# A change to a kernel

A Trainium2 kernel in raw Bass. Each change is traced through the code before it is run; then its result is given, and at the end why.

## The inputs

From the reference program:

~~~python
D_MODEL = 1024
BATCH = 1
SEQ = 256
DEPTH = 2
CHUNK = 64
N_MIXERS = 2
N_SSM_LAYERS = (DEPTH + N_MIXERS - 1) // N_MIXERS
N_ATTN_LAYERS = DEPTH // N_MIXERS
SSM_GROUP = 16
SSM_GROUPS = D_MODEL // SSM_GROUP
SSM_STATE = 64
DT_MIN = 1e-3
DT_MAX = 1e-1
DIFF_HEAD_DIM = 64
DIFF_HEADS = D_MODEL // (2 * DIFF_HEAD_DIM)
V_HEAD_DIM = 2 * DIFF_HEAD_DIM
ROPE_THETA = 10000.0
Q_BLOCK = 128
N_EXPERT_GROUPS = 4
EXPERTS_PER_GROUP = 8
TOP_K = 2
D_EXPERT = D_MODEL // 4
EPS = 1e-6
kernel_name = "hybrid_s5_diffattn_hiermoe_stream"
_drawn_inputs = setup_inputs
def setup_inputs(seed: int = 0) -> dict:
    key = jax.random.key(seed)
    ks = jax.random.split(key, 32)
    f32 = jnp.float32
    def nrm(k, shape, scale):
        return jax.random.normal(k, shape, f32) * scale
    NA, NB, L = N_SSM_LAYERS, N_ATTN_LAYERS, DEPTH
    G, P, HG = SSM_GROUPS, SSM_STATE, SSM_GROUP
    NG, NE, F = N_EXPERT_GROUPS, EXPERTS_PER_GROUP, D_EXPERT
    D = D_MODEL
    n_idx = jnp.arange(P, dtype=f32)
    return {
        'x': nrm(ks[0], (BATCH, SEQ, D), 1.0),
        'norm_mix_g': 1.0 + nrm(ks[1], (L, D), 0.02),
        'norm_ffn_g': 1.0 + nrm(ks[2], (L, D), 0.02),
        'final_norm_g': 1.0 + nrm(ks[3], (D,), 0.02),
        'ssm_w_in': nrm(ks[4], (NA, D, D), D ** -0.5),
        'ssm_lam_re': -0.5 + nrm(ks[5], (NA, G, P), 0.01),
        'ssm_lam_im': math.pi * n_idx + nrm(ks[6], (NA, G, P), 0.01),
        'ssm_log_dt': jax.random.uniform(ks[7], (NA, G), f32, math.log(DT_MIN), math.log(DT_MAX)),
        'ssm_b_re': nrm(ks[8], (NA, G, P, HG), (0.5 / HG) ** 0.5),
        'ssm_b_im': nrm(ks[9], (NA, G, P, HG), (0.5 / HG) ** 0.5),
        'ssm_c_re': nrm(ks[10], (NA, G, HG, P), (0.5 / P) ** 0.5),
        'ssm_c_im': nrm(ks[11], (NA, G, HG, P), (0.5 / P) ** 0.5),
        'ssm_d': nrm(ks[12], (NA, D), 1.0),
        'ssm_w_glu': nrm(ks[13], (NA, D, 2 * D), D ** -0.5),
        'attn_w_qkv': nrm(ks[14], (NB, D, 3 * D), D ** -0.5),
        'attn_lambda_q1': nrm(ks[15], (NB, DIFF_HEAD_DIM), 0.1),
        'attn_lambda_k1': nrm(ks[16], (NB, DIFF_HEAD_DIM), 0.1),
        'attn_lambda_q2': nrm(ks[17], (NB, DIFF_HEAD_DIM), 0.1),
        'attn_lambda_k2': nrm(ks[18], (NB, DIFF_HEAD_DIM), 0.1),
        'attn_subln_g': 1.0 + nrm(ks[19], (NB, V_HEAD_DIM), 0.02),
        'attn_w_o': nrm(ks[20], (NB, D, D), D ** -0.5),
        'moe_w_router_group': nrm(ks[21], (L, D, NG), D ** -0.5),
        'moe_b_router_group': nrm(ks[22], (L, NG), 0.01),
        'moe_w_router_expert': nrm(ks[23], (L, D, NG, NE), D ** -0.5),
        'moe_b_router_expert': nrm(ks[24], (L, NG, NE), 0.01),
        'moe_w_gate': nrm(ks[25], (L, NG, NE, D, F), D ** -0.5),
        'moe_w_up': nrm(ks[26], (L, NG, NE, D, F), D ** -0.5),
        'moe_w_down': nrm(ks[27], (L, NG, NE, F, D), F ** -0.5),
    }
def setup_inputs(seed=0):
    import zlib
    import numpy as np
    out = dict(_drawn_inputs(seed))
    spreads = {}
    factors = {'final_norm_g': 3.013, 'ssm_lam_re': 8.0, 'attn_subln_g': 3.108}
    for name, (base, spread) in spreads.items():
        noise = np.random.default_rng([zlib.crc32(name.encode()), seed]).standard_normal(out[name].shape)
        drawn = base * np.exp(spread * noise) if base else spread * noise
        out[name] = __import__('jax').numpy.asarray(drawn.astype(out[name].dtype))
    for name, factor in factors.items():
        out[name] = (out[name] * factor).astype(out[name].dtype)
    return out
~~~

## The kernel

This version passes the check below. Parts that the changes do not touch are left out, as marked.

~~~python
import math
from contextlib import ExitStack
import numpy as np
import concourse.bass as bass
from concourse import mybir
F32 = mybir.dt.float32
I32 = mybir.dt.int32
BF16 = mybir.dt.bfloat16
ALU = mybir.AluOpType
ACT = mybir.ActivationFunctionType
AX = mybir.AxisListType
P = 128
D = 1024
T = 256
TT = T // P
KD = D // P
# ... lines 17 to 22 left out
SEG = 8
# ... lines 24 to 27 left out
E = NG * NE
QE = 4
NQ = E // QE
SLOTS = 32
# ... lines 32 to 42 stand in the diff
C_BEFORE = C_ID + P
C_ONES = C_BEFORE + P // 2
C_MINUS = C_ONES + P // 2
C_SLOT = C_MINUS + P // 2
C_SKIP = C_SLOT + T + SLOTS
C_ROPE = C_SKIP + PC
C_STEP = C_ROPE + TT * 4 * 32
C_UPTO = C_STEP + NQ * 7
C_TURN = C_UPTO + 9 * 8
# ... lines 52 to 65 stand in the diff
    c = np.zeros((P, C_N), np.float32)
    i = np.arange(P)
    c[:, C_ID:C_ID + P] = np.eye(P)
    ones = np.full((P, P), 0x3F80, np.uint16)
# ... lines 70 to 78 left out
    for tt in range(TT):
        c[:, C_ROPE + 128 * tt:C_ROPE + 128 * (tt + 1)] = rope[tt]
    c[:, C_STEP:C_STEP + NQ * 7] = np.tile(SLOTS * np.arange(1, 8), NQ)
# ... lines 82 to 84 left out
def spread(ap, axis, n):
    a = ap.unsqueeze(axis)
    shape = list(a.shape)
    shape[axis] = n
    return a.to_broadcast(shape)
def build(nc, a, out):
    with ExitStack() as ctx:
# ... lines 92 to 94 left out
        def sem(name):
            return ctx.enter_context(nc.semaphore(name))
        ring = sb("ring", [P, UNITS, UNIT])
        x = sb("x", [P, TT, D])
        xr = sb("xr", [P, TT, KD, P])
        hT = sb("hT", [P, KD, T])
        gains = sb("gains", [P, 2, D])
# ... lines 102 to 104 left out
        small = sb("small", [P, 64])
        cum = [sb(f"cum{l}", [P, 17], I32) for l in range(2)]
        work = sb("work", [P, 18560])
        ps = ctx.enter_context(nc.psum_tensor("ps", [P, 8, 512], F32))
        ident = con[:, C_ID:C_ID + P]
        before = con[:, C_BEFORE:C_ONES].bitcast(BF16)
        ones = con[:, C_ONES:C_MINUS].bitcast(BF16)
        minus = con[:, C_MINUS:C_SLOT].bitcast(BF16)
        def part(off, n):
            return work[:, off:off + n]
        Fw = part(0, 4096).rearrange("p (r c) -> p r c", r=PAIRS)
        W2 = part(4096, 8192).rearrange("p (i r c) -> p i r c", i=2, r=PAIRS)
        X = part(12288, 64 * M).rearrange("p (i l r h) -> p i l r h", i=2, l=SEG, r=PAIRS)
# ... lines 118 to 134 left out
        bb1 = xr[:, 1, :, :].rearrange("p k q -> p (k q)")
# ... lines 136 to 150 left out
        t3 = xr[:, 0, 0:4, :].rearrange("p k q -> p (k q)")
        t4 = xr[:, 0, 4:8, :].rearrange("p k q -> p (k q)")
        scanP, scanQ = (hT[:, 4 * n:4 * n + 4, :].rearrange("p k t -> p (k t)") for n in range(2))
        powers_ps = ps[:, 6, 0:480].rearrange("p (i j r) -> p i j r", i=3, j=5)
        second_ps = ps[:, 7, :]
        lam_ps = ps[:, 3, 0:128].rearrange("p (n r) -> p n r", n=4)
        sig = part(2048, 1024).rearrange("p (n c) -> p n c", n=2)
# ... lines 158 to 166 stand in the diff
        sel = part(o, 128).bitcast(BF16).rearrange("p (a s) -> p a s", a=TT)
        o += 128
        scw = part(o, 256).rearrange("p (a s) -> p a s", a=TT)
# ... lines 170 to 176 left out
        o += 512
        lowest = part(o, 1024)
        o += 1024
# ... lines 180 to 185 stand in the diff
        o += 1024
        lg = part(o, 72).rearrange("p (a n) -> p a n", a=TT)
        o += 72
# ... lines 189 to 196 left out
        items = part(o, 2 * ITEMS + NQ).bitcast(I32)
        o += 2 * ITEMS + NQ
# ... lines 199 to 207 left out
        at = part(9216, 512)
# ... lines 209 to 214 left out
        Pb = xr[:].rearrange("p a k q -> p a (k q)").rearrange("p b (i n) -> p b i n", i=2)
        atT = gains[:, 0, :].rearrange("p (b n) -> p b n", b=2)
# ... lines 217 to 219 left out
        s_d = sem("d_in")
        s_con, s_x, s_lam, s_bc, s_router, s_gain0, s_gains, s_gain, s_att = (
            sem(n) for n in ("con_in", "x_in", "lam_in", "bc_in", "router_in", "gain0_in", "gains_in", "gain_in", "att_in"))
        landed = [sem(f"landed{u}") for u in range(SLOTN)]
        out_done = sem("out_done")
# ... lines 225 to 230 stand in the diff
        lam_ready, lam_psum, c_psum, c_ready = (sem(n) for n in ("lam_ready", "lam_psum", "c_psum", "c_ready"))
        cleared, half_clear, rest_clear, warm = sem("cleared"), sem("half_clear"), sem("rest_clear"), sem("warm")
        u_done, u4_ready, u4_late = sem("u_done"), sem("u4_ready"), sem("u4_late")
        w1_ready, w1_first, w2_ready, w1_turned, w1T_ready = (
            sem(n) for n in ("w1_ready", "w1_first", "w2_ready", "w1_turned", "w1T_ready"))
        part_ready = sem("part_ready")
        k_done, k_ready, f_ready, v_done = (sem(n) for n in ("k_done", "k_ready", "f_ready", "v_done"))
        v_kept_x, v_kept_late = sem("v_kept_x"), sem("v_kept_late")
        bbar_ready, block_b, pow_ready = sem("bbar_ready"), sem("block_b"), sem("pow_ready")
        state = sem("state")
        y_done, gelu_ready, g_turned, g_ready = (sem(n) for n in ("y_done", "gelu_ready", "g_turned", "g_ready"))
        glu_done, sig_ready, glu_prod = sem("glu_done"), sem("sig_ready"), sem("glu_prod")
        logits_done, gate_sub, gate_exp, mask_ready, pos_done, cum_ready = (
            sem(n) for n in ("logits_done", "gate_sub", "gate_exp", "mask_ready", "pos_done", "cum_ready"))
        sel_ready, scw_ready, gathered, xg_ready = (sem(n) for n in ("sel_ready", "scw_ready", "gathered", "xg_ready"))
        gate_done, gu_done, sil_ready, hid_ready, turned = (
# ... lines 247 to 253 stand in the diff
        scores_done, peak_ready, exp_ready, att_ready, att_turned, attT_ready, av_done = (
            sem(n) for n in ("scores_done", "peak_ready", "exp_ready", "att_ready", "att_turned", "attT_ready", "av_done"))
        osq, ovar, oroot, o_ready, o_turned, oT_ready, wo_done = (
            sem(n) for n in ("osq", "ovar", "oroot", "o_ready", "o_turned", "oT_ready", "wo_done"))
        final_ready = sem("final_ready")
        places = [ring[:, u, :] for u in range(UNITS)] + [part(10208, UNIT), part(10208 + UNIT, UNIT), part(6112, UNIT)]
# ... lines 260 to 265 stand in the diff
        def slot_of(i):
            return plan[i][0]
        def landing(i):
            slot, _, count = plan[i]
            return landed[slot], count
        def unit(l, q, j):
            return 56 * l + 6 * q + j
        total_S = [ps[:, 2 * tt:2 * tt + 2, :].rearrange("p b n -> p (b n)") for tt in range(TT)]
        MOST = 2 * MAXPASS * NQ
        def passes_of(eng, l, q):
            return (eng.value_load(cum[l][0:1, q + NQ:q + NQ + 1], min_val=0, max_val=MOST),
                    eng.value_load(cum[l][0:1, q:q + 1], min_val=1, max_val=MAXPASS))
        def passes_through(eng, l, q=NQ - 1):
            return eng.value_load(cum[l][0:1, NQ + q + 1:NQ + q + 2], min_val=1, max_val=MOST)
        def first_item(eng, l):
            return 0 if l == 0 else eng.value_load(cum[0][0:1, 2 * NQ:2 * NQ + 1], min_val=1, max_val=MOST) + 1
        def stack(copy, b, n):
# ... lines 283 to 285 left out
            return copy(dst, ups[32 * quad:32 * quad + 32, :, :, :, SB - 1 - j])
        def inputs_kept(copy, o, b):
            src = ps[:, 2 * (o % 2) + b, :].rearrange("p (r i l h) -> p i l r h", r=4, i=2, l=SEG)
# ... lines 289 to 295 left out
        def _(sp):
            for tt in range(TT):
                sp.dma_start(x[:, tt, :], a["x"][0, tt * P:(tt + 1) * P, :]).then_inc(s_x, 16)
            sp.dma_start(con[:], a["con"]).then_inc(s_con, 16)
            def columns(i, w, c0, kp):
                u = i if i < UNITS else slot_of(i)
                src = w.rearrange("(p k) n -> p k n" if kp else "(k p) n -> p k n", k=KD)
                sp.dma_start(win[u], src[:, :, c0:c0 + 512]).then_inc(landed[u], 16)
            columns(0, a["ssm_w_in"][0], 0, False)
            for i, n in enumerate(("re", "im")):
                sp.dma_start(Bn[:, i, :, :], a["ssm_b_" + n][0].rearrange("(r g) p h -> (g p) r h", g=2)).then_inc(s_bc, 16)
                sp.dma_start(Cn[:, i, :, :], a["ssm_c_" + n][0].rearrange("(c g) h p -> (g h) c p", g=8)).then_inc(s_bc, 16)
            columns(1, a["ssm_w_in"][0], 512, False)
            for i, g in ((1, a["norm_ffn_g"][0]), (2, a["norm_mix_g"][1]), (3, a["norm_ffn_g"][1])):
                sp.dma_start(gq[:, i, :], g.rearrange("(k q) -> q k" if i == 2 else "(q k) -> q k", k=KD)).then_inc(s_gains, 16)
            for l in range(2):
                sp.dma_start(wr[:, l, :, 0:NG], a["moe_w_router_group"][l].rearrange("(p k) n -> p k n", k=KD)).then_inc(s_router, 16)
                sp.dma_start(wr[:, l, :, NG:], a["moe_w_router_expert"][l].rearrange("(p k) g e -> p k (g e)", k=KD)).then_inc(s_router, 16)
                sp.dma_start(rb[:, l, 0:NG], a["moe_b_router_group"][l].partition_broadcast(P)).then_inc(s_router, 16)
                sp.dma_start(rb[:, l, NG:], a["moe_b_router_expert"][l].rearrange("g e -> (g e)").partition_broadcast(P)).then_inc(s_router, 16)
            def whole(l, q, j):
                i = unit(l, q, j)
                here, _ = landing(i)
                name = ("moe_w_gate", "moe_w_up", "moe_w_down")[j // 2]
# ... lines 320 to 328 stand in the diff
                u = GLU_AT[half][c]
                src = a["ssm_w_glu"][0].rearrange("(k p) n -> p k n", k=KD)
                c0 = 1024 * half + 512 * c
                sp.dma_start(win[u], src[:, :, c0:c0 + 512]).then_inc(landed[u], 16)
            sp.wait_ge(u_done, 4)
            glu(0, 0)
            sp.wait_ge(u_done, 8)
            glu(1, 0)
            sp.wait_ge(v_done, 8)
            glu(0, 1)
            glu(1, 1)
            sp.wait_ge(k_done, 4)
            sp.wait_ge(w2_ready, 4)
            sp.wait_ge(y_done, 4)
            whole(0, 0, 0)
            whole(0, 0, 1)
            sp.wait_ge(g_turned, 4)
            whole(0, 0, 2)
            whole(0, 0, 3)
            sp.wait_ge(glu_done, 3)
            whole(0, 0, 4)
            whole(0, 0, 5)
            sp.wait_ge(glu_done, 4)
            whole(0, 1, 0)
            whole(0, 1, 1)
            through = {}
            def freed(i):
                slot, last, _ = plan[i]
# ... lines 357 to 362 stand in the diff
                    if c < 6:
                        sp.wait_ge(qkv_done, 7 + c)
                    else:
                        sp.wait_ge(wo_done, c - 3)
                    return
                at = last if last < 6 * NQ else last - 6 * NQ - 8
                l, q, j = int(last > 6 * NQ), at // 6, at % 6
                if (l, q) not in through:
                    sp.wait_ge(cum_ready, l + 1)
                    through[l, q] = passes_through(sp, l, q)
                if j < 2:
                    sp.wait_ge(gate_done, through[l, q])
                elif j < 4:
                    sp.wait_ge(gu_done, through[l, q])
                else:
                    sp.wait_ge(down_done, through[l, q] * 2 + 1)
            for i in range(8, 6 * NQ):
                freed(i)
                whole(0, i // 6, i % 6)
            for c in range(8):
                freed(unit(0, NQ, c))
                if c < 6:
                    columns(unit(0, NQ, c), a["attn_w_qkv"][0], 512 * c, False)
                else:
                    columns(unit(0, NQ, c), a["attn_w_o"][0], 512 * (c - 6), False)
            sp.wait_ge(x_new, 2)
            sp.dma_start(gains[:, 1, :], a["final_norm_g"].partition_broadcast(P)).then_inc(s_gain, 16)
            for i in range(6 * NQ):
                freed(unit(1, 0, i))
                if i == 8:
                    sp.wait_ge(wo_done, 4)
                whole(1, i // 6, i % 6)
            for tt in range(TT):
                sp.wait_ge(final_ready, tt + 1)
                sp.dma_start(out[0, tt * P:(tt + 1) * P, :], xr[:, tt, :, :].rearrange("p k q -> p (k q)")).then_inc(out_done, 16)
            sp.wait_ge(out_done, 32)
        @block.gpsimd
        def _(pool):
# ... lines 401 to 412 left out
            pool.wait_ge(hT_psum, 1)
# ... lines 414 to 439 left out
        def _(act):
            def dma(dst, src, s):
                act.dma_start(dst, src).then_inc(s, 16)
# ... lines 443 to 449 stand in the diff
                               accum_out=small[:, 8 + tt:9 + tt]).then_inc(squares, 1)
            def keep_turned(i, banks):
                for b in range(2):
                    if i == 0:
                        act.wait_ge(hT_psum, b + 1)
                    for k in (2 * b, 2 * b + 1):
                        ins = act.activation(hT[:, k, :], ps[:, banks + b, 256 * (k % 2):256 * (k % 2) + 256], ACT.Copy,
                                             scale=gq[:, i, k:k + 1])
# ... lines 458 to 474 stand in the diff
            def root_tile(i, tt):
                act.wait_ge(var_ready, VARS[i] + tt)
                act.activation(small[:, 12 + tt:13 + tt], small[:, 10 + tt:11 + tt], ACT.Sqrt).then_inc(root_ready, 1)
            def keep_tile(i, tt):
                act.wait_ge(hT_psum, TURNED[i] + tt)
                for k in range(4):
                    ins = act.activation(hT[:, k, tt * P:(tt + 1) * P], ps[:, TURN_AT[i][tt], P * k:P * k + P], ACT.Copy,
                                         scale=gq[:, i, k:k + 1])
                ins.then_inc(hT_ready, 1)
            act.wait_ge(warm, 1)
            act.activation(small[:, 40:41], small[:, 41:42], ACT.Sqrt)
# ... lines 486 to 488 left out
            act.wait_ge(var_ready, 1)
            act.activation(small[:, 12:14], small[:, 10:12], ACT.Sqrt).then_inc(root_ready, 1)
            act.wait_ge(s_lam, 48)
# ... lines 492 to 498 stand in the diff
            act.activation(lam[:, 6, :], lam[:, 6, :], ACT.Sin).then_inc(sin_ready, 1)
            for n in range(4):
                ins = act.activation(part(8192 + 1024 * n, 1024), con[:, 0:1024], ACT.Copy, scale=0.0)
            ins.then_inc(rest_clear, 1)
            act.wait_ge(c_psum, 1)
            for i in range(2):
                act.copy(Cc[:, i, :, :].rearrange("p r c -> p (r c)"), ps[:, 4 + i, :]).then_inc(c_ready, 1)
# ... lines 506 to 511 left out
            def stack_by(b, ns):
                act.wait_ge(u_done, 2 * b + 2)
                for n in ns:
                    stack(act.copy, b, n).then_inc(u4_ready, 1)
            act.wait_ge(normed, 2)
# ... lines 517 to 519 left out
            for i in range(2):
                for g in range(2):
                    h = slice(64 * g, 64 * g + 64)
                    act.copy(BB[i][h, :, 16 * g:16 * g + 16], Bb[h, i, :, :]).then_inc(block_b, 1)
            def first(o):
# ... lines 525 to 528 left out
                for i in range(2):
                    act.copy(W1[o % 2][:, i, :, 0, :], BB[i][:, OCT * o:OCT * o + OCT, :]).then_inc(w1_first, 1)
# ... lines 531 to 537 left out
            def keep_x(o):
                for b in range(2):
                    act.wait_ge(v_done, 2 * o + b + 1)
                    inputs_kept(act.copy, o, b).then_inc(v_kept_late, 1)
            def own(half):
                act.wait_ge(k_ready, half + 1)
                if half == 0:
                    act.wait_ge(cleared, 6)
                for j in range(SB):
                    for r in range(4):
                        kps = ps[32 * r:32 * r + 32, 6 + half, :].rearrange("p (q n) -> p q n", q=KD // 2)
                        dst = Fw[32 * j:32 * j + 32, 16 * half:16 * half + 16, :].rearrange("p (q a) n -> p q a n", a=4)
                        act.copy(dst[:, :, r, 32 * (3 - j):P], kps[:, :, 0:32 * (j + 1)]).then_inc(f_ready, 1)
# ... lines 551 to 607 left out
            def moe(l):
                act.activation(small[:, 40:41], small[:, 41:42], ACT.Exp)
                banks = [(tt, b) for tt in range(TT) for b in range(2)]
                def keep_part(i, done, counter, n):
                    tt, b = banks[n]
                    act.wait_ge(done, 4 * l + n + 1)
                    act.copy(parts[i][:, tt, 4 * b:4 * b + 4, :].rearrange("p k q -> p (k q)"), ps[:, BACK[tt][b], :]).then_inc(counter, 1)
# ... lines 615 to 627 left out
                act.copy(xg[:, 4:8, :].rearrange("p k s -> p (k s)"), ps[:, 5, :]).then_inc(xg_ready, 1)
                for q in range(NQ):
                    n0, passes = passes_of(act, l, q)
                    with act.Fori(0, passes) as p:
# ... lines 632 to 636 left out
                        act.wait_ge(scat1, n + 1)
                        act.copy(turned_both, ps[:, 7, :]).then_inc(back_ready, 1)
                        act.wait_ge(gathered, 2 * n + 2 * l + 4)
                        act.copy(xg[:, 4:8, :].rearrange("p k s -> p (k s)"), ps[:, 5, :]).then_inc(xg_ready, 1)
                        act.wait_ge(down_done, 2 * n + 3)
                        act.copy(yy[:, 512:1024], ps[:, 7, :]).then_inc(y1_ready, 1)
# ... lines 643 to 650 left out
            def keep_v(tt):
                for c in range(4, 6):
                    act.wait_ge(qkv_done, 6 * tt + c + 1)
                    act.copy(vv[:, tt, 512 * c - 2048:512 * c - 1536], ps[:, c if tt == 0 else c % 2, :]).then_inc(v_kept, 1)
# ... lines 655 to 658 left out
            def soft(g):
                b, _, heads, sbank, _, _, _ = groups[g]
# ... lines 661 to 671 left out
            def keep_att(g):
# ... lines 673 to 675 left out
                act.copy(atT[:, g % 2, :], ps[:, groups[g][4], :]).then_inc(attT_ready, 1)
            def keep_o(g):
# ... lines 678 to 682 left out
                act.copy(dst, ps[:, groups[g][5], 0:512 if g < 2 else 256]).then_inc(osq, 1)
            def root_o(n):
                c0, c1 = (0, 8) if n == 0 else (8 + 2 * n - 2, 8 + 2 * n)
                act.wait_ge(ovar, n + 1)
                act.activation(oroots[:, c0:c1], ovars[:, c0:c1], ACT.Sqrt).then_inc(oroot, 1)
            def keep_oT(n):
                act.wait_ge(o_turned, n + 1)
                if n < 2:
                    dst, src = oT[:, 4 * n:4 * n + 4, 0:P], ps[:, 5 - n, :]
                else:
                    dst, src = oT[:, 2 * n - 4:2 * n - 2, P:2 * P], ps[:, 4, 0:2 * P]
                act.copy(dst, src.rearrange("p (h t) -> p h t", t=P)).then_inc(oT_ready, 1)
# ... lines 695 to 725 left out
            root_tile(3, 0)
# ... lines 727 to 732 left out
            keep_tile(3, 0)
            square_tile(1, 8)
            root_tile(3, 1)
            keep_tile(3, 1)
            total = moe(1)
            norm(4, total + 1)
        @block.vector
        def _(dve):
# ... lines 741 to 745 left out
            TTo, TS, STT, RED = dve.tensor_tensor, dve.tensor_scalar, dve.scalar_tensor_tensor, dve.tensor_reduce
            def norm(i):
                dve.wait_ge(squares, 2 * i + 2)
# ... lines 749 to 763 stand in the diff
                for b in (2, 3):
                    dve.wait_ge(hT_psum, TURNED[i] if i else b + 1)
                    TTo(hT[:, 2 * b:2 * b + 2, :], ps[:, banks + b, :].rearrange("p (k t) -> p k t", k=2),
                        spread(gq[:, i, 2 * b:2 * b + 2], 2, 256), ALU.mult).then_inc(hT_late, 1)
            def var_tile(i, tt):
                dve.wait_ge(squares, 2 * i + 1 + tt)
                TS(small[:, 10 + tt:11 + tt], small[:, 8 + tt:9 + tt], 1.0 / D, EPS, ALU.mult, ALU.add).then_inc(var_ready, 1)
            def norm_tile(i, tt):
                dve.wait_ge(root_ready, VARS[i] + tt)
                link(dve.reciprocal(small[:, 14 + tt:15 + tt], small[:, 12 + tt:13 + tt]))
                scale_tile(tt)
            def keep_tile(i, tt):
                dve.wait_ge(hT_psum, TURNED[i] + tt)
                TTo(hT[:, 4:8, tt * P:(tt + 1) * P], ps[:, TURN_AT[i][tt] + 1, :].rearrange("p (k t) -> p k t", k=4),
                    spread(gq[:, i, 4:8], 2, P), ALU.mult).then_inc(hT_late, 1)
            dve.memset(small[:, 41:42], 1.0).then_inc(warm, 1)
# ... lines 780 to 785 left out
            dve.wait_ge(squares, 2)
            TS(small[:, 10:12], small[:, 8:10], 1.0 / D, EPS, ALU.mult, ALU.add).then_inc(var_ready, 1)
            dve.wait_ge(root_ready, 1)
            link(dve.reciprocal(small[:, 14:16], small[:, 12:14]))
            dve.wait_ge(s_con, 16)
            for tt in range(TT):
                scale_tile(tt)
            dve.wait_ge(dt_ready, 1)
            dtb = spread(small[0:32, 2:4], 2, 64)
# ... lines 795 to 803 left out
            link(STT(V(1), V(0), -C1, L(3), ALU.mult, ALU.add))
            link(STT(V(1), V(0), -C2, V(1), ALU.mult, ALU.add))
            link(STT(V(1), V(0), -C3, V(1), ALU.mult, ALU.add))
            PI_IN = 3.1415925
            link(TS(L(6), V(1), PI_IN, -PI_IN, ALU.min, ALU.max))
            link(STT(V(2), L(6), -1.0, L(6), ALU.mult, ALU.max))
            link(TS(L(5), V(2), -1.0, math.pi / 2, ALU.mult, ALU.add))
            dve.sem_inc(arg_ready, 1)
# ... lines 812 to 818 stand in the diff
            link(TTo(V(1), L(4), L(5), ALU.mult))
            link(TTo(V(2), L(4), L(6), ALU.mult))
            link(TS(V(3), V(1), -1.0, None, ALU.add))
# ... lines 822 to 905 left out
            def skips(half):
                dve.wait_ge(k_done, 2 * half + 2)
                taps = ps[:, 6 + half, :].rearrange("p (q n) -> p q n", q=KD // 2)[:, :, 0:PC]
                TTo(taps, taps, skip[:, 4 * half:4 * half + 4, :], ALU.add).then_inc(k_ready, 1)
# ... lines 910 to 919 left out
            def carries(half):
                rs = slice(16 * half, 16 * half + 16)
                at = lambda h: X[:, :, 0, rs, h]
# ... lines 923 to 976 left out
            def moe(l):
# ... lines 978 to 1074 left out
                for q in range(NQ):
# ... lines 1076 to 1091 left out
                        weigh(strip1, n + 2 * l + 1)
                        dve.wait_ge(gathered, 2 * n + 2 * l + 4)
                        dve.wait_ge(scw_ready, 2 * n + 2 * l + 4)
                        select(strip2, slots2)
                if l == 0:
# ... lines 1097 to 1107 stand in the diff
            link(TTo(rope1[:, 0:128].rearrange("p (n c) -> p n c", n=2), l4[:, :, 0, :], l4[:, :, 1, :], ALU.mult))
            RED(asm[:, 0:2], rope1[:, 0:128].rearrange("p (n c) -> p n c", n=2), AX.X, ALU.add).then_inc(lam_sum, 1)
            dve.wait_ge(lam_exp, 1)
# ... lines 1111 to 1113 left out
            def rotate(tt, c):
# ... lines 1115 to 1122 left out
                src = ps[:, c if tt == 0 else c % 2, :].rearrange("p (h n) -> p h n", h=8)
                ra, rc = (v.rearrange("p (h n) -> p h n", h=8) for v in (rope1, rope2))
                TTo(ra, src, spread(cs, 1, 8), ALU.mult).then_inc(dstep, 1)
                TTo(rc[:, :, 0:32], src[:, :, 32:64], spread(sn[:, 0:32], 1, 8), ALU.mult).then_inc(dstep, 1)
                count[0] += 2
                link(TTo(rc[:, :, 32:64], src[:, :, 0:32], spread(sn[:, 32:64], 1, 8), ALU.mult))
                TTo(nat[:, c % 2, :], rope1, rope2, ALU.add).then_inc(qkv_kept, 1)
            def peak(g):
                b, _, heads, sbank, _, _, _ = groups[g]
# ... lines 1132 to 1140 left out
            def combine(g):
                b, _, heads, _, _, _, _ = groups[g]
# ... lines 1143 to 1170 left out
            def norm_o(n):
                hv, cols, _ = spread_o(n)
# ... lines 1173 to 1208 left out
            var_tile(3, 0)
            norm_o(3)
            norm_tile(3, 0)
            var_o(4)
            norm_o(4)
            keep_tile(3, 0)
            add_mix(2, 2)
            add_mix(3, 3)
            var_tile(3, 1)
            norm_tile(3, 1)
            keep_tile(3, 1)
            moe(1)
            norm(4)
        @block.tensor
        def _(pe):
# ... lines 1224 to 1242 stand in the diff
                if tt == 0:
                    pe.wait_ge(s_router, 128)
                pe.wait_ge(hT_ready, 4 * l + 3 + tt)
                pe.wait_ge(hT_late, 4 * l + 3 + tt)
                for k in range(KD):
                    ins = mm(ps[:, 5, 36 * tt:36 * tt + 36], hT[:, k, tt * P:(tt + 1) * P], wr[:, l, k, :],
                             start=(k == 0), stop=(k == KD - 1))
                if tt == TT - 1:
                    ins.then_inc(logits_done, 1)
# ... lines 1252 to 1258 stand in the diff
                if c == 6:
                    pe.wait_ge(bbar_ready, 1)
                for k in range(KD):
                    if c == 0 and k % 2 == 0:
                        pe.wait_ge(hT_ready if k < 4 else hT_late, k // 2 % 2 + 1)
                    ins = mm(ps[:, c // 2, 256 * (c % 2):256 * (c % 2) + 256], win[c // 4][:, k, P * (c % 4):P * (c % 4) + P],
                             hT[:, k, :], start=(k == 0), stop=(k == KD - 1))
                ins.then_inc(u_done, 1)
            def turn_params():
                pe.wait_ge(lam_ready, 1)
                pe.wait_ge(s_d, 16)
                for n in range(4):
                    pe.transpose(lam_ps[:, n, :], lam2[:, n + 1, :], ident[0:32, 0:32]).then_inc(lam_psum, 1)
                pe.transpose(ps[:, 3, 192:200], drep[0:8, :], ident[0:8, 0:8]).then_inc(lam_psum, 1)
                pe.wait_ge(s_bc, 64)
                idg = ident.rearrange("p (r g h) -> p r g h", g=2, h=16)
                for i in range(2):
                    for q in range(KD):
                        for g in range(2):
                            ins = mm(ps[64 * g:64 * g + 64, 4 + i, 64 * q:64 * q + 64], Cn[:, i, q, :], idg[:, :, g, :],
# ... lines 1279 to 1367 left out
            def glu(n, ks):
                tt, c = n % 2, n // 2
                for k in ks:
                    if k % 2 == 0:
                        pe.wait_ge(g_ready, k // 2 + 1)
                    for half in range(2):
                        u = GLU_AT[half][c]
                        if k == 0:
                            pe.wait_ge(landed[u], 16 * DENSE[u])
                        ins = mm(ps[:, GLU_OUT[n] + half, :], gT[:, k, tt * P:(tt + 1) * P], win[u][:, k, :],
# ... lines 1378 to 1391 left out
            turn_g(3)
            glu(0, range(4, KD))
            glu(2, range(4, KD))
# ... lines 1395 to 1401 stand in the diff
                    for k in range(4):
                        ins = mm(ps[:, BACK[tt][b], P * k:P * k + P], hT[:, 4 * b + k, tt * P:(tt + 1) * P], ident,
                                 start=(k == 0), stop=False, skip_group_check=True)
                    ins.then_inc(h_back, 1)
                def less(i, ready, done, n):
                    tt, b = banks[n]
                    pe.wait_ge(ready, 4 * l + n + 1)
                    mm(ps[:, BACK[tt][b], :], minus, parts[i][:, tt, 4 * b:4 * b + 4, :].rearrange("p k q -> p (k q)"),
                       start=False, stop=(i == 1), skip_group_check=True).then_inc(done, 1)
                for n in range(4):
                    less(0, p0_ready, r1_done, n)
                    if n < 3:
                        residual(l, n // 2, n % 2)
# ... lines 1415 to 1417 left out
                mm(ps[:, 5, 128:160], before, msk[:, 0, :], start=True, stop=True)
                mm(ps[:, 5, 160:192], before, msk[:, 1, :], start=True, stop=False)
                mm(ps[:, 5, 160:192], ones, msk[:, 0, :], start=False, stop=True)
                mm(ps[:, 5, 192:224], ones, msk[:, 0, :], start=True, stop=False)
                mm(ps[:, 5, 192:224], ones, msk[:, 1, :], start=False, stop=True).then_inc(pos_done, 1)
# ... lines 1423 to 1429 stand in the diff
                            for i in range(3):
                                ins = mm(ps[:, 4 + k // 4, P * (k % 4):P * (k % 4) + P], parts[i][:, tt, k, :], sel[:, tt, :],
                                         start=(tt == 0 and i == 0), stop=(tt == TT - 1 and i == 2))
                        if k % 4 == 3:
                            ins.then_inc(gathered, 1)
                def wait_landed(q, j):
                    for e in range(2):
                        here, count = landing(unit(l, q, j + e))
                        pe.wait_ge(here, count)
                    return [slot_of(unit(l, q, j + e)) for e in range(2)]
                def project_pair(q, j, done):
                    slots = wait_landed(q, j)
                    for k in range(KD):
                        for e in range(QE):
                            s = slice(32 * e, 32 * e + 32)
                            ins = mm(ps[s, 6 + j // 2, 0:256], xg[:, k, s], pairs[slots[e // 2]][e % 2][:, k, :],
                                     start=(k == 0), stop=(k == KD - 1))
                    ins.then_inc(done, 1)
                def turn_hid(n):
                    pe.wait_ge(scw_ready, 2 * n + 2 * l + 2)
                    pe.wait_ge(hid_ready, n + 2)
                    for tt in range(TT):
                        pe.transpose(ps[:, 7, 256 + P * tt:256 + P * tt + P], scw[:, tt, :], ident)
# ... lines 1453 to 1459 left out
                for q in range(NQ):
                    n0, passes = passes_of(pe, l, q)
                    with pe.Fori(0, passes) as p:
# ... lines 1463 to 1471 left out
                        pe.wait_ge(back_ready, n + 1)
                        for half in range(2):
                            for k in range(2):
                                for e in range(QE):
                                    s = slice(32 * e, 32 * e + 32)
                                    ins = mm(ps[s, 6 + half, :], hidT[:, P * k + 32 * e:P * k + 32 * e + 32],
                                             downs[slots[e // 2]][e % 2][:, k, 512 * half:512 * half + 512],
                                             start=(k == 0), stop=(k == 1))
                            ins.then_inc(down_done, 1)
                        for half, (y_here, scat) in enumerate(((y0_ready, scat0), (y1_ready, scat1))):
                            pe.wait_ge(y_here, n + 1)
                            for tt in range(TT):
                                ins = mm(ps[:, 2 * tt + half, :], swT[:, P * tt:P * tt + P],
                                         yy[:, 512 * half:512 * half + 512], start=False, stop=True, skip_group_check=True)
                            ins.then_inc(scat, 1)
            turn_tile(1, 0)
            glu(3, range(KD))
            logits(0, 0)
# ... lines 1490 to 1496 stand in the diff
                if tt:
                    if c in (0, 1):
                        pe.wait_ge(qkv_kept, 2)
                    elif c in (2, 3):
# ... lines 1501 to 1503 left out
                for k in range(KD):
                    ins = mm(ps[:, c if tt == 0 else c % 2, :], hT[:, k, tt * P:(tt + 1) * P], win[slot][:, k, :],
                             start=(k == 0), stop=(k == KD - 1))
                ins.then_inc(qkv_done, 1)
            def turn_qk(tt, c):
# ... lines 1509 to 1512 left out
                for h in range(4):
                    ins = pe.transpose(ps[:, (6 if tt == 0 else 2) + c % 2, P * h:P * h + P], nat[:, c % 2, P * h:P * h + P], ident)
                ins.then_inc(qk_turned, 1)
            def scores(g):
                b, h0, heads, sbank, _, _, _ = groups[g]
# ... lines 1518 to 1534 left out
            def values(g):
                b, h0, heads, _, _, obank, col = groups[g]
# ... lines 1537 to 1542 left out
                for h in range(heads):
                    for k in range(b + 1):
                        n = (b + 1) * h + k
                        ins = mm(ps[:, obank, col + P * h:col + P * h + P], atT[:, g % 2, P * n:P * n + P],
                                 vv[:, k, P * (h0 + h):P * (h0 + h) + P], start=(k == 0), stop=(k == b))
                ins.then_inc(av_done, 1)
            def turn_o(n):
                pe.wait_ge(o_ready, max(n, 1))
                src = osb[0][:, 512 * n:512 * n + 512] if n < 2 else osb[1][:, 256 * (n - 2):256 * (n - 2) + 256]
                for h in range(src.shape[1] // P):
                    ins = pe.transpose(ps[:, 5 if n == 0 else 4, P * h:P * h + P], src[:, P * h:P * h + P], ident)
                ins.then_inc(o_turned, 1)
            def out_proj(c, bank):
                slot = slot_of(unit(0, NQ, 6 + c))
                pe.wait_ge(*landing(unit(0, NQ, 6 + c)))
                pe.wait_ge(oT_ready, 2)
                for k in range(KD):
                    ins = mm(ps[:, bank, :], oT[:, k, 0:P], win[slot][:, k, :], start=(k == 0), stop=(k == KD - 1))
                ins.then_inc(wo_done, 1)
            def out_add(g):
# ... lines 1563 to 1565 left out
                for c in range(2):
                    for k in (h0, h0 + 1):
                        ins = mm(ps[:, 2 + c, :], oT[:, k, P:2 * P], win[slot_of(unit(0, NQ, 6 + c))][:, k, :],
# ... lines 1569 to 1583 stand in the diff
            pe.wait_ge(v_kept, 2)
            scores(0)
            project(1, 0)
# ... lines 1587 to 1645 left out
~~~

## The check

Each version is built for the chip and then run in the instruction-level simulator with its race detector on. The run must end, and the outputs must be finite and agree with the reference within bounds. A version can fail by a data race, a semaphore race, a deadlock, NaN or inf, wrong values, a read of memory that it has not written, or a refusal by the build. The simulator fills memory that was never written with NaN and refuses most reads of bytes that still belong to an earlier tile.

## Change 1, to the kernel above

~~~diff
--- before.py
+++ after.py
@@ -32,11 +32,12 @@
 MAXPASS = T // SLOTS
 UNIT = 4096
 UNITS = 6
-SLOTN = 10
+SLOTN = 11
 TURNS = (4, 5, 6, 7, 0, 1, 3, 2)
 LATE = 8
 SPLIT = 9
-DENSE = (2, 2, 1, 1, 0, 0, 0, 0, 0, 0)
+SPLIT1 = 10
+DENSE = (2, 2, 1, 1, 0, 0, 0, 0, 0, 0, 0)
 ITEMS = 32
 NO = -1.0e30
 C_ID = 0
@@ -52,14 +53,16 @@
 C_N = C_TURN + 1
 def slot_plan():
     dense = range(6 * NQ, 6 * NQ + 16)
-    order, used, plan = [(s, None) for s in TURNS] + [(LATE, None), (SPLIT, None)], list(DENSE), []
+    order, used, plan = [(s, None) for s in TURNS] + [(LATE, None), (SPLIT, None), (SPLIT1, None)], list(DENSE), []
     for i in range(2 * 6 * NQ + 8):
-        at = next(n for n, (s, _) in enumerate(order) if not (s == LATE and i in dense) and not (s == SPLIT and i >= 6 * NQ))
+        at = next(n for n, (s, _) in enumerate(order) if not (s == LATE and i in dense) and not (s == SPLIT and i >= 6 * NQ) and not (s == SPLIT1 and i <= 6 * NQ + 16))
         if i == 6 * NQ + 16:
             at = next(n for n, (s, _) in enumerate(order) if s == LATE)
+        if i == 6 * NQ + 17:
+            at = next(n for n, (s, _) in enumerate(order) if s == SPLIT1)
         slot, last = order.pop(at)
         used[slot] += 1
-        plan.append((slot, last, (32 if slot == SPLIT else 16) * used[slot]))
+        plan.append((slot, last, (32 if slot in (SPLIT, SPLIT1) else 16) * used[slot]))
         order.append((slot, i))
     return plan
 def constants():
@@ -158,9 +161,9 @@
         GLU_AT = ((0, 3), (1, 2))
         GLU_OUT = (4, 6, 0, 2)
         GLU_ORDER = (0, 2, 1, 3)
-        TURN_AT = {1: (4, 6), 3: (0, 6)}
-        VARS = (1, 2, 4, 5, 7)
-        TURNED = (4, 5, 7, 8)
+        TURN_AT = {1: (4, 6), 2: (6, 4), 3: (0, 6)}
+        VARS = (1, 2, 4, 6, 8)
+        TURNED = (4, 5, 7, 9)
         o = 0
         xg = part(o, 1024).rearrange("p (k s) -> p k s", k=KD)
         o += 1024
@@ -180,6 +183,7 @@
         parts = [v.bitcast(BF16).rearrange("p (a k q) -> p a k q", a=TT, k=KD)
                  for v in (xr[:, 0, :, :].rearrange("p k q -> p (k q)"), xr[:, 1, :, :].rearrange("p k q -> p (k q)"), lowest)]
         scales = part(3072, 2 * P).rearrange("p (a n) -> p a n", a=TT)
+        grow = part(18432, P)
         gq = part(18400, 4 * KD).rearrange("p (i k) -> p i k", i=4)
         BACK = ((4, 3), (6, 7))
         yy = part(o, 1024)
@@ -225,6 +229,7 @@
         dstep, pstep = sem("dve_steps"), sem("pool_steps")
         squares, var_ready, root_ready, normed = (sem(n) for n in ("squares", "var_ready", "root_ready", "normed"))
         hT_psum, hT_ready, hT_late = sem("hT_psum"), sem("hT_ready"), sem("hT_late")
+        g_psum, g_kept = sem("g_psum"), sem("g_kept")
         h_back, p0_ready, p1_ready, r1_done, r2_done = (sem(n) for n in ("h_back", "p0_ready", "p1_ready", "r1_done", "r2_done"))
         mixed = sem("mixed")
         dt_ready, er_ready, arg_ready, sin_ready = (sem(n) for n in ("dt_ready", "er_ready", "arg_ready", "sin_ready"))
@@ -247,7 +252,7 @@
             sem(n) for n in ("gate_done", "gu_done", "sil_ready", "hid_ready", "turned"))
         down_done, y0_ready, y1_ready, scat0, scat1 = (
             sem(n) for n in ("down_done", "y0_ready", "y1_ready", "scat0", "scat1"))
-        back_ready, x_new = sem("back_ready"), sem("x_new")
+        back_ready, x_new, x_free = sem("back_ready"), sem("x_new"), sem("x_free")
         qkv_done, qkv_kept, v_kept, qk_turned, qkT_ready = (
             sem(n) for n in ("qkv_done", "qkv_kept", "v_kept", "qk_turned", "qkT_ready"))
         lam_sum, lam_exp = sem("lam_sum"), sem("lam_exp")
@@ -260,6 +265,7 @@
         win = [v.rearrange("p (k n) -> p k n", k=KD) for v in places]
         halves = [(v[:, 0:UNIT // 2], v[:, UNIT // 2:UNIT]) for v in places]
         halves.append((gains[:].rearrange("p a n -> p (a n)"), hT[:].rearrange("p k t -> p (k t)")))
+        halves.append((x[:].rearrange("p a n -> p (a n)"), hT[:].rearrange("p k t -> p (k t)")))
         pairs = [[v.rearrange("p (k f) -> p k f", k=KD) for v in both] for both in halves]
         downs = [[v.rearrange("p (k n) -> p k n", k=2) for v in both] for both in halves]
         plan = slot_plan()
@@ -320,9 +326,9 @@
                 w = a[name][l].rearrange("g e r c -> (g e) (r c)")
                 e0 = QE * q + 2 * (j % 2)
                 src = w[e0:e0 + 2, :].rearrange("e (p n) -> p e n", p=P)
-                if slot_of(i) == SPLIT:
+                if slot_of(i) in (SPLIT, SPLIT1):
                     for e in range(2):
-                        sp.dma_start(halves[SPLIT][e], src[:, e, :]).then_inc(here, 16)
+                        sp.dma_start(halves[slot_of(i)][e], src[:, e, :]).then_inc(here, 16)
                 else:
                     sp.dma_start(places[slot_of(i)].rearrange("p (e n) -> p e n", e=2), src).then_inc(here, 16)
             def glu(half, c):
@@ -357,6 +363,8 @@
                 if last is None:
                     if slot == SPLIT:
                         sp.wait_ge(h_back, 4)
+                    if slot == SPLIT1:
+                        sp.wait_ge(x_free, 2)
                     return
                 if 6 * NQ <= last < 6 * NQ + 8:
                     c = last - 6 * NQ
@@ -443,7 +451,7 @@
             dma(lam[:, 0, :], a["ssm_lam_re"][0].rearrange("(r g) p -> r (g p)", g=2), s_lam)
             dma(lam[:, 1, :], a["ssm_lam_im"][0].rearrange("(r g) p -> r (g p)", g=2), s_lam)
             dma(small[0:32, 0:2], a["ssm_log_dt"][0].rearrange("(r g) -> r g", g=2), s_lam)
-            dma(gq[:, 0, :], a["norm_mix_g"][0].rearrange("(k q) -> q k", k=KD), s_gain0)
+            dma(grow[0:8, :], a["norm_mix_g"][0].rearrange("(k q) -> k q", k=KD), s_gain0)
             dma(drep[0:8, :], a["ssm_d"][0].rearrange("(c p) -> c p", p=P), s_d)
             def square(tt, src):
                 act.activation(xr[:, tt, :, :].rearrange("p k q -> p (k q)"), src, ACT.Square,
@@ -458,17 +466,19 @@
                     ins.then_inc(hT_ready, 1)
             def norm(i, first):
                 act.activation(small[:, 40:41], con[:, C_TURN:C_TURN + 1], ACT.Sqrt)
+                act.wait_ge(scat1, first)
                 for tt in range(TT):
-                    if tt == 0:
-                        act.wait_ge(scat1, first)
-                    elif i == 2:
+                    if i == 2 and tt == 1:
                         act.wait_ge(x_new, 1)
                     square(tt, total_S[tt])
-                act.wait_ge(var_ready, VARS[i])
-                act.activation(small[:, 12:14], small[:, 10:12], ACT.Sqrt).then_inc(root_ready, 1)
-                if i < 4:
-                    act.wait_ge(hT_psum, TURNED[i])
-                    keep_turned(i, 4)
+                    if i == 2:
+                        root_tile(2, tt)
+                if i == 2:
+                    keep_tile(2, 0)
+                    keep_tile(2, 1)
+                else:
+                    act.wait_ge(var_ready, VARS[i])
+                    act.activation(small[:, 12:14], small[:, 10:12], ACT.Sqrt).then_inc(root_ready, 1)
             def square_tile(tt, added):
                 act.wait_ge(mixed, added)
                 square(tt, x[:, tt, :])
@@ -492,7 +502,9 @@
             act.activation(small[0:32, 2:4], small[0:32, 0:2], ACT.Exp).then_inc(dt_ready, 1)
             act.wait_ge(er_ready, 1)
             act.activation(lam[:, 4, :], lam[:, 2, :], ACT.Exp).then_inc(sin_ready, 1)
-            act.wait_ge(s_gain0, 16)
+            act.wait_ge(g_psum, 1)
+            act.copy(gq[:, 0, :], ps[:, 7, 0:KD]).then_inc(g_kept, 1)
+            act.wait_ge(g_kept, 1)
             keep_turned(0, 0)
             act.wait_ge(arg_ready, 1)
             act.activation(lam[:, 5, :], lam[:, 5, :], ACT.Sin).then_inc(sin_ready, 1)
@@ -749,15 +761,10 @@
                 TS(small[:, 10:12], small[:, 8:10], 1.0 / D, EPS, ALU.mult, ALU.add).then_inc(var_ready, 1)
                 dve.wait_ge(root_ready, VARS[i])
                 link(dve.reciprocal(small[:, 14:16], small[:, 12:14]))
-                if i == 2:
-                    for tt in range(TT):
-                        scale_tile(tt)
-                    keep_turned(2, 4)
-                else:
-                    dve.wait_ge(s_gain, 16)
-                    for tt in range(TT):
-                        STT(xr[:, tt, :, :].rearrange("p k q -> p (k q)"), total_S[tt], small[:, 14 + tt:15 + tt],
-                            gains[:, 1, :], ALU.mult, ALU.mult).then_inc(final_ready, 1)
+                dve.wait_ge(s_gain, 16)
+                for tt in range(TT):
+                    STT(xr[:, tt, :, :].rearrange("p k q -> p (k q)"), total_S[tt], small[:, 14 + tt:15 + tt],
+                        gains[:, 1, :], ALU.mult, ALU.mult).then_inc(final_ready, 1)
             def scale_tile(tt):
                 TS(scales[:, tt, :], ident, small[:, 14 + tt:15 + tt], None, ALU.mult).then_inc(normed, 1)
             def keep_turned(i, banks):
@@ -812,7 +819,7 @@
             link(TTo(V(0), L(0), L(0), ALU.mult))
             link(TTo(V(1), L(1), L(1), ALU.mult))
             link(TTo(V(0), V(0), V(1), ALU.add))
-            dve.wait_ge(s_gain0, 16)
+            dve.wait_ge(g_kept, 1)
             keep_turned(0, 0)
             link(dve.reciprocal(V(0), V(0)))
             dve.wait_ge(sin_ready, 3)
@@ -1097,11 +1104,15 @@
                     total = passes_through(dve, 0)
                     dve.wait_ge(scat1, total + 1)
                     dve.tensor_copy(x[:, 1, :], total_S[1]).then_inc(x_new, 1)
-                    dve.wait_ge(squares, 5)
+                    var_tile(2, 0)
                     dve.tensor_copy(x[:, 0, :], total_S[0]).then_inc(x_new, 1)
                     dve.wait_ge(x_new, 2)
+                    norm_tile(2, 0)
+                    var_tile(2, 1)
+                    norm_tile(2, 1)
+                    keep_tile(2, 0)
+                    keep_tile(2, 1)
             moe(0)
-            norm(2)
             lambda_init = 0.8 - 0.6 * math.exp(-0.3)
             dve.wait_ge(s_att, 80)
             l4 = lam4.rearrange("p (n i) c -> p n i c", i=2)
@@ -1224,19 +1235,18 @@
             mm = pe.matmul
             def by_k(tt):
                 return x[:, tt, :].rearrange("p (q k) -> p k q", k=KD)
-            def turn(i):
-                pe.wait_ge(normed, 2 * i + 2)
+            def turn():
+                pe.wait_ge(normed, 2)
                 for b in range(4):
                     for k in (2 * b, 2 * b + 1):
                         for tt in range(TT):
-                            ins = mm(ps[:, (4 if i else 0) + b, 256 * (k % 2) + P * tt:256 * (k % 2) + P * tt + P], x[:, tt, P * k:P * k + P],
+                            ins = mm(ps[:, b, 256 * (k % 2) + P * tt:256 * (k % 2) + P * tt + P], x[:, tt, P * k:P * k + P],
                                      scales[:, tt, :], start=True, stop=True)
-                    if i == 0 or b == 3:
-                        ins.then_inc(hT_psum, 1)
+                    ins.then_inc(hT_psum, 1)
             def turn_tile(i, tt):
                 pe.wait_ge(normed, 2 * i + 1 + tt)
                 for k in range(KD):
-                    ins = mm(ps[:, TURN_AT[i][tt] + k // 4, P * (k % 4):P * (k % 4) + P], by_k(tt)[:, k, :], scales[:, tt, :],
+                    ins = mm(ps[:, TURN_AT[i][tt] + k // 4, P * (k % 4):P * (k % 4) + P], x[:, tt, P * k:P * k + P] if i == 2 else by_k(tt)[:, k, :], scales[:, tt, :],
                              start=True, stop=True)
                 ins.then_inc(hT_psum, 1)
             def logits(l, tt):
@@ -1252,7 +1262,9 @@
             for first in (turned, down_done, scat0, scat1):
                 pe.sem_inc(first, 1)
             pe.wait_ge(s_con, 16)
-            turn(0)
+            pe.wait_ge(s_gain0, 16)
+            pe.transpose(ps[:, 7, 0:KD], grow[0:KD, :], ident[0:KD, 0:KD]).then_inc(g_psum, 1)
+            turn()
             def inputs(c):
                 if c % 4 == 0:
                     pe.wait_ge(landed[c // 4], 16)
@@ -1395,7 +1407,7 @@
             glu(1, range(4, KD))
             def residual(l, tt, half):
                 pe.wait_ge(mixed, 4 * l + 2 + 2 * tt)
-                mm(ps[:, 2 * tt + half, :], ident, x[:, tt, 512 * half:512 * half + 512], start=True, stop=True)
+                return mm(ps[:, 2 * tt + half, :], ident, x[:, tt, 512 * half:512 * half + 512], start=True, stop=True)
             def moe(l):
                 banks = [(tt, b) for tt in range(TT) for b in range(2)]
                 for tt, b in banks:
@@ -1423,7 +1435,7 @@
                 less(1, p1_ready, r2_done, 2)
                 less(1, p1_ready, r2_done, 3)
                 pe.wait_ge(part_ready, 4 * l + 2)
-                residual(l, 1, 1)
+                residual(l, 1, 1).then_inc(x_free, 1)
                 def gather(ks):
                     for k in ks:
                         for tt in range(TT):
@@ -1490,7 +1502,6 @@
             turn_tile(1, 1)
             logits(0, 1)
             moe(0)
-            turn(2)
             def project(tt, c):
                 slot = slot_of(unit(0, NQ, c))
                 pe.wait_ge(*landing(unit(0, NQ, c)))
@@ -1569,15 +1580,19 @@
                                  start=(k == 0), stop=(k == KD - 1))
                     if g == 5:
                         ins.then_inc(wo_done, 1)
-            pe.wait_ge(hT_ready, 6)
-            pe.wait_ge(hT_late, 6)
+            turn_tile(2, 0)
+            pe.wait_ge(hT_ready, 5)
+            pe.wait_ge(hT_late, 5)
             project(0, 0)
+            turn_tile(2, 1)
             project(0, 1)
             turn_qk(0, 0)
             project(0, 2)
             turn_qk(0, 1)
             project(0, 3)
             turn_qk(0, 2)
+            pe.wait_ge(hT_ready, 6)
+            pe.wait_ge(hT_late, 6)
             project(0, 4)
             turn_qk(0, 3)
             project(0, 5)
~~~

### Trace

1. Hunks in order.
- Constants: SLOTN 11, SPLIT1 = 10, DENSE one longer; one more `landed` semaphore.
- `slot_plan`: SPLIT1 is barred for i ≤ 64 (NQ = 8), forced at i = 65, counts 32 per use.
- TURN_AT[2] = (6, 4); VARS (1,2,4,6,8); TURNED (4,5,7,9).
- New `grow = part(18432, P)`; semaphores `g_psum`, `g_kept`, `x_free`.
- `halves[10]` = (x, hT); `whole` and `freed` serve SPLIT1 after `x_free` ≥ 2.
- ACT: gain 0 loaded into `grow[0:8]`; `norm(2)` per tile; `gq[:,0,:]` copied from bank 7.
- DVE: `norm` serves only i = 4; waits `g_kept`; per-tile norm 2 at the end of `moe(0)`.
- PE: `turn()` only for norm 0; `turn_tile(2,·)`; transpose of `grow` into bank 7; `residual(l,1,1)` increments `x_free`; `turn_tile(2,1)` placed after `project(0,0)`.

2. `grow`. It covers work columns 18432..18559, the end of 18560; `gq` covers 18400..18431, so they are disjoint. The DMA writes partitions 0..7, PE waits `s_gain0` 16 and reads `grow[0:8]`. The fp32 transpose gives [128, 8] in bank 7, and `gq[q,0,k]` = g[128k+q], the former `(k q) -> q k` layout. ACT waits `g_psum` 1, copies, waits `g_kept` 1; DVE waits `g_kept` 1. Is `second_ps` (bank 7) written before the copy? `inputs(0)` waits `hT_ready` 1, incremented by ACT after the copy, so later matmuls follow it. The writers of `second_ps` are in lines left out.

3. Counts for norm 2. `var_ready`: 1 (norm 0), 2–3 (norm 1), 4–5 (norm 2), 6–7 (norm 3), 8 (final): VARS agrees, and `root_ready` runs alike. `hT_psum`: 4 from `turn()`, then 5–6, 7–8, 9–10: TURNED agrees. `normed`: `turn_tile(2,tt)` waits 5 and 6, given by `scale_tile(0)`, `scale_tile(1)`. `hT_ready` and `hT_late` reach 5 and 6 per tile; `logits(1,·)` still waits 7 and 8. `squares` 5, 6 match `2*i+1+tt`.

4. Cycle in norm 2? ACT: square 0, root 0 (var 4), wait `x_new` 1, square 1, root 1 (var 5), keeps. DVE: copy x1, `var_tile(2,0)`, copy x0, `norm_tile(2,0)`, `var_tile(2,1)`, `norm_tile(2,1)`, keeps. PE: `turn_tile(2,0)`, waits keep 5, `project(0,0)`, `turn_tile(2,1)`. Each wait is met by an instruction earlier in this chain. DVE `keep_tile(2,1)` waits `hT_psum` 8, which needs `project(0,0)` and so the landing of unit 48; `freed(48)` waits only on layer 0 counters. No cycle.

5. Banks 0–3 between ACT and DVE. DVE copies `total_S[1]` (banks 2–3) while ACT squares banks 0–1; square 1 waits `x_new` 1; the copy of `total_S[0]` follows `squares` 5 through `var_tile(2,0)`. `project(0,0)` writes bank 0 after `normed` 5, which follows `x_new` 2. `project(0,2)` writes bank 2 after `normed` 6, which follows `squares` 6. Ordered.

6. Banks 4–7. `turn_tile(2,0)` writes 6–7 after `normed` 5, itself after `scat1` total+1, which follows `y0_ready`/`y1_ready`. `turn_tile(2,1)` writes 4–5. The last ACT copy of bank 5 into `xg` precedes root 1 on ACT, and `normed` 6 follows `root_ready` 5; the Trainium skill, "PSUM — Partial Sum Buffer", states ScalarE's queue is strict FIFO. The DVE read of bank 4 is in lines left out, but sits before `norm_tile(2,1)` on DVE. ACT reads 6 then 4, DVE 7 then 5: never one bank. `turn_qk(0,0)` writes bank 6 after `hT_ready` 5 and `hT_late` 5. `project(0,4)` writes bank 4 after the new waits for 6. Between them, projects use banks 0–3 and hT columns 0:128, while the keeps write 128:256. Layout: `x[:, tt, P*k:P*k+P]` matches `gq[:,2]` loaded `(k q) -> q k`.

7. Slot plan by hand. i = 0..9 take 4,5,6,7,0,1,3,2,8,9; slot 10 stays at the front, skipped; the cycle of ten repeats. i = 40..47 take 4,5,6,7,0,1,3,2. For i = 48..63, 8, 9, 10 are skipped: 4,5,6,7,0,1,3,2 twice. i = 64 takes 8 (last 38); i = 65 takes 10 with last None. From i = 66: 4,5,6,7,0,1,3,2, then 74 → 8, 75 → 10, period ten. Slot 10 holds 65, 75, 85, 95, counts 32, 64, 96, 128. With at = last − 56: unit 65 is q 1, j 3; `freed(75)` waits `gu_done` ≥ `through[1,1]`; 75 is q 3, j 1 (`gate_done`); 85 is q 4, j 5 (`down_done`·2+1). The `l = int(last > 48)` is 1 for these. Each reuse waits for the last reader.

8. SP order. At loop index 8 SP waits `wo_done` 4 and loads unit 64; at 9 it waits `x_free` 2. PE reaches `residual(1,1,1)` before its q loop and needs no unit ≥ 65 for that. `x_free` is 1 after layer 0 and 2 after layer 1, from one engine; no other increment can meet 2.

9. Who reads x in layer 1 after `x_free` 2? PE: `turn_tile(2,·)`, `turn_tile(3,·)` and the four residuals; the Trainium skill, "TensorE: Matmul & The Clock Gate", states matmuls start and end in program order, so the increment covers all earlier ones. ACT `square_tile(1, 8)` precedes `normed` 8, waited by `turn_tile(3,1)`, whose result `logits(1,1)` needs before `moe(1)`. `add_mix` writes precede `mixed`. The final `norm(4)` reads `total_S` and writes `xr`; the copy into x exists only under `l == 0`. x is free.

10. Who reads hT after `x_free` 2? PE: `logits(1,·)` and the `h_back` matmuls, all earlier on PE than `residual(l,1,1)`. The passing SPLIT slot releases hT at `h_back` 4, and the layer 1 counterpart, `h_back` 8, precedes `x_free` 2 in PE order. The keeps that write hT (`hT_ready`/`hT_late` 8) are waited by `logits(1,1)`. `gather` reads `parts` and `sel`, not hT. Slot 9's last use is unit 39, read in layer 0 before norm 2 rewrites hT. Any attention alias of hT or x in lines left out precedes `wo_done`. Shapes: x and hT are each 2048 wide, equal to UNIT/2.

11. Removed blocks. `turn(2)` carried `normed` 6, now split per tile. ACT's `hT_psum` wait and DVE's `squares` 5 wait reappear in `keep_tile` and `var_tile`. `small` columns: `var_tile(2,1)` writes column 11 and root 0 reads 10, and `norm_tile(2,0)` before it waits for root 0; `scale_tile(0)` follows a linked reciprocal. `scales[:,1]` is written while PE reads `scales[:,0]`. Square 0 writes `xr[:,0]` after `scat1`, unchanged. Three more semaphores and one `landed` are small growth.

12. Weighing. No printed line leaves a fault. The riskiest new access is the DMA of unit 65 over x and hT, closed by `sp.wait_ge(x_free, 2)` on the last residual matmul. Next is `project(0,4)` over bank 4, closed by `pe.wait_ge(hT_ready, 6)`. Residual risk lies in unseen users of `grow`'s columns and bank 7. The version is expected to pass.

Verdict before the run: it passes the check (chance of passing: 70 in 100).

### Result

The version passed the check. It also gave the right result on a Trainium2 chip.

## Why change 1 passed

A near version failed with a data race:

~~~text
PsumBankConflict: PSUM bank conflict (core 0): Activation READ(ps) and the earlier DVE READ(ps) both use PSUM bank 0, partitions 0-31, and nothing orders them: the earlier instruction is DVE instruction #448 and engine Activation is only synchronized with DVE instructions through #443.
Prior Instruction I-3711 : DVE TensorCopy wait:S[scat1]>=R[DVE_tmp_3708] out=[dt.float32@x_set:[[2048, 128], [1, 1024]]] in=[dt.float32@ps_set:[[4096, 128], [1, 1024]]]  update:S[x_new]++1
[cut]
~~~

From that version to this one:

~~~diff
--- before.py
+++ after.py
@@ -469,4 +469,6 @@
                 act.wait_ge(scat1, first)
                 for tt in range(TT):
+                    if i == 2 and tt == 1:
+                        act.wait_ge(x_new, 1)
                     square(tt, total_S[tt])
                     if i == 2:
@@ -1102,9 +1104,11 @@
                     total = passes_through(dve, 0)
                     dve.wait_ge(scat1, total + 1)
-                    for tt in range(TT):
-                        dve.tensor_copy(x[:, tt, :], total_S[tt]).then_inc(x_new, 1)
-                        var_tile(2, tt)
-                        dve.wait_ge(x_new, tt + 1)
-                        norm_tile(2, tt)
+                    dve.tensor_copy(x[:, 1, :], total_S[1]).then_inc(x_new, 1)
+                    var_tile(2, 0)
+                    dve.tensor_copy(x[:, 0, :], total_S[0]).then_inc(x_new, 1)
+                    dve.wait_ge(x_new, 2)
+                    norm_tile(2, 0)
+                    var_tile(2, 1)
+                    norm_tile(2, 1)
                     keep_tile(2, 0)
                     keep_tile(2, 1)
~~~

The weak place is the end of `moe(0)`, where ScalarE squares `total_S[tt]` and VectorE copies the same PSUM into `x`. The rule comes from the message and from the Trainium skill, "PSUM — Partial Sum Buffer", and the two agree: two engines in one bank × quadrant collide, even read against read, unless a semaphore orders them.

In the near version `dve.tensor_copy(x[:, tt, :], total_S[tt])` began with tile 0 (banks 0–1) behind `scat1` alone. `square(tt, total_S[tt])` for tile 0 also waited only on `scat1`. I-3711 is that copy: 1024 wide, waiting on `scat1`, incrementing `x_new`. The message does not print the Activation read of bank 0, but the printed lines leave the tile 0 square: ScalarE's next step, `root_tile(2, 0)`, waits for `var_ready` from `var_tile(2, 0)`, which follows the copy on VectorE, so every later ScalarE read is ordered after the copy.

This version crosses the tiles. VectorE first copies `total_S[1]` (banks 2–3) while ScalarE squares banks 0–1. `var_tile(2, 0)` waits for `squares` 2·2+1+0 = 5, so the copy of `total_S[0]` follows the tile 0 square. `root_tile(2, 0)`, which waits for `var_ready` from `var_tile(2, 0)`, already holds the tile 1 square until banks 2–3 are copied, and `act.wait_ge(x_new, 1)` asks for the same; dropping that line alone was not run.

The kernel before the change had the same guard: tile 1 copied first, `dve.wait_ge(squares, 5)`, and `act.wait_ge(x_new, 1)`.

The trace in hindsight. Step 5 decided it: it named both orderings, `x_new` 1 and `squares` 5 through `var_tile(2,0)`. Step 12 did not rank that pair among the riskiest accesses, though the near version failed there.

Steps 2 (other writers of bank 7), 6 (the VectorE read of bank 4) and 10 (attention aliases of `hT` or `x`) rested on left-out lines. The passing run settles these, and step 12's doubt about other users of `grow`'s columns, for the race detector. The run on the chip gave the right result.

To carry over. When a norm is reordered per tile and ScalarE and VectorE both read the same PSUM total behind one shared wait, list the banks each engine reads first and find a semaphore between the two readers of every bank; reads collide too.
